# A change to a kernel

A Trainium2 kernel in Tile for eight cores. Each change is traced through the code before it is run; then its result is given, and at the end why.

## The inputs

From the reference program:

~~~python
D_MODEL = 2048
BATCH = 1
SEQ = 256
DEPTH = 1
CTX_LEN = 256
GRID_W = 64
N_BRANCH = 4
BRANCH_W = D_MODEL // N_BRANCH
GROUP_W = 128
N_GROUPS = BRANCH_W // GROUP_W
N_IN_SLICES = 8
IN_W = N_IN_SLICES * BRANCH_W
POOL_WINDOWS = (2, 4, 8, 16)
CHUNK = 128
CONV_W = 4
LRU_C = 8.0
NA_HEADS = N_GROUPS
NA_HEAD_DIM = GROUP_W
NA_WIN_R = 8
NA_WIN_C = 16
D_FF = -(-(8 * D_MODEL) // (3 * 256)) * 256
EPS = 1e-6
NEG_INF = -1e30
kernel_name = "hybrid_pool_sgu_rglru_natten_gated_merge"
_drawn_inputs = setup_float32
def setup_float32(seed: int = 0) -> dict:
    key = jax.random.key(0)
    ks = jax.random.split(key, 32)
    f32 = jnp.float32
    D = D_MODEL
    def nrm(k, shape, std):
        return jax.random.normal(k, shape, f32) * std
    a_c = jax.random.uniform(ks[21], (DEPTH, 2, BRANCH_W), f32, 0.9, 0.999)
    a_base = a_c ** (1.0 / LRU_C)
    return {
        "x": nrm(ks[0], (BATCH, SEQ, D), 1.0),
        "c": nrm(ks[1], (BATCH, D), 1.0),
        "ctx": nrm(ks[2], (BATCH, CTX_LEN, D), 1.0),
        "c_ctx": nrm(ks[3], (D,), 1.0),
        "w_mod": nrm(ks[4], (DEPTH, D, 6 * D), 0.5 * D ** -0.5),
        "b_mod": nrm(ks[5], (DEPTH, 6 * D), 0.02),
        "g_mix": 1.0 + nrm(ks[6], (DEPTH, D), 0.02),
        "g_ffn": 1.0 + nrm(ks[7], (DEPTH, D), 0.02),
        "g_final": 1.0 + nrm(ks[8], (D,), 0.02),
        "w_in": nrm(ks[9], (DEPTH, D, IN_W), D ** -0.5),
        "w_pool": nrm(ks[10], (DEPTH, N_GROUPS, GROUP_W, GROUP_W), GROUP_W ** -0.5),
        "pool_scale": 1.0 + nrm(ks[11], (DEPTH, BRANCH_W), 0.1),
        "gmlp_ln_g": 1.0 + nrm(ks[12], (DEPTH, BRANCH_W), 0.02),
        "w_sp": nrm(ks[13], (DEPTH, N_GROUPS, CHUNK, CHUNK), CHUNK ** -0.5),
        "b_sp": 1.0 + nrm(ks[14], (DEPTH, N_GROUPS, CHUNK), 0.1),
        "conv_w": nrm(ks[15], (DEPTH, CONV_W, BRANCH_W), CONV_W ** -0.5),
        "conv_b": nrm(ks[16], (DEPTH, BRANCH_W), 0.02),
        "w_rg": nrm(ks[17], (DEPTH, 2, N_GROUPS, GROUP_W, GROUP_W), GROUP_W ** -0.5),
        "b_rg": nrm(ks[18], (DEPTH, 2, BRANCH_W), 0.1),
        "w_ig": nrm(ks[19], (DEPTH, 2, N_GROUPS, GROUP_W, GROUP_W), GROUP_W ** -0.5),
        "b_ig": nrm(ks[20], (DEPTH, 2, BRANCH_W), 0.1),
        "lru_lam": jnp.log(a_base) - jnp.log1p(-a_base),
        "rpb": nrm(ks[22], (DEPTH, NA_HEADS, 2 * NA_WIN_R - 1, 2 * NA_WIN_C - 1), 0.1),
        "w_branch": nrm(ks[23], (DEPTH, N_BRANCH, BRANCH_W, D), BRANCH_W ** -0.5),
        "w_gate": nrm(ks[24], (DEPTH, D, N_BRANCH, D), D ** -0.5),
        "w_out": nrm(ks[25], (DEPTH, D, D), D ** -0.5),
        "w_ffn_gate": nrm(ks[26], (DEPTH, D, D_FF), D ** -0.5),
        "w_ffn_up": nrm(ks[27], (DEPTH, D, D_FF), D ** -0.5),
        "w_ffn_down": nrm(ks[28], (DEPTH, D_FF, D), D_FF ** -0.5),
    }
def setup_float32(seed=0):
    import zlib
    import numpy as np
    out = dict(_drawn_inputs(seed))
    spreads = {}
    factors = {'g_mix': 5.79,
     'g_ffn': 33.597,
     'g_final': 23.021,
     'pool_scale': 14.576,
     'gmlp_ln_g': 67.16,
     'b_sp': 14.015,
     'b_rg': 23.971,
     'b_ig': 20.673,
     'rpb': 200.0,
     'conv_b': 10.387}
    for name, (base, spread) in spreads.items():
        noise = np.random.default_rng([zlib.crc32(name.encode()), seed]).standard_normal(out[name].shape)
        drawn = base * np.exp(spread * noise) if base else spread * noise
        out[name] = __import__('jax').numpy.asarray(drawn.astype(out[name].dtype))
    for name, factor in factors.items():
        out[name] = (out[name] * factor).astype(out[name].dtype)
    return out
def setup_inputs():
    return {k: jnp.asarray(v).astype(jnp.bfloat16) for k, v in setup_float32(0).items()}
~~~

## The kernel

This version passes the check below. Parts that the changes do not touch are left out, as marked.

~~~python
from contextlib import ExitStack
from concourse import mybir
import concourse.bass as bass
AF = mybir.ActivationFunctionType
OP = mybir.AluOpType
BF = mybir.dt.bfloat16
F32 = mybir.dt.float32
ET = mybir.EngineType
AX = ("core_a", "core_b", "hbm")
GX = ("core_a", "core_b")
G8 = [list(range(8))]
EPS = 1e-6
NEG = -1e30
FB = 704
def input_shard_spec():
    return {
        "ctx": (None, AX, None),
        "w_gate": (None, None, None, AX),
        "w_branch": (None, None, None, AX),
        "w_out": (None, None, AX),
        "w_ffn_gate": (None, None, AX),
        "w_ffn_up": (None, None, AX),
# ... lines 23 to 37 left out
def kernel(tc, ins, outs):
    nc = tc.nc
    V, S, PE, PL, SP = nc.vector, nc.scalar, nc.tensor, nc.gpsimd, nc.sync
    es = ExitStack()
    with es:
# ... lines 43 to 46 left out
        def bank(dt=F32):
            return psp.tile([128, 512] if dt == F32 else [128, 1024], dt, name="ps", tag="ps")
        hx = keep.tile([128, 8, 516], BF, name="hx")
        cx = keep.tile([128, 8, 512], BF, name="cx")
        m1g = keep.tile([128, 8, 4, 2], F32, name="m1g")
        m2g = keep.tile([128, 8, 4], F32, name="m2g")
        stg = keep.tile([128, 8, 4], F32, name="stg")
        ag = [keep.tile([128, 8, 6 + h, 128], BF, name=f"ag{h}") for h in range(2)]
# ... lines 55 to 61 left out
        incs = {}
        def send(i, dst, src, a2a=False):
            pat = "R p S f -> S p R f" if a2a else "R p f -> S p R f"
            if len(dst.shape) == 4:
                dst = dst.rearrange("p r a b -> p r (a b)")
            kw = {"rearrange": pat} if a2a else {"repeat": pat}
            incs[i] = (cc.remote_dma_broadcast_einops(dst, src, remote_sem=cc.sems[i], **kw), dst)
        def wait(i):
            inc, dst = incs[i]
            cc.wait_inc(cc.sems[i], inc, acquire=[dst])
# ... lines 72 to 75 left out
        xcn = ring.tile([128, 2, 2048], BF, name="rg", tag="rg")
        xc, xn = xcn[0:64, 0, :], xcn[0:64, 1, :]
        S.dma_start(out=xcn[32:64, 0, :], in_=ins["ctx"][0])
        vr1 = keep.tile([48, 128], BF, name="vr1")
        S.dma_start(out=vr1[0:16, :], in_=rows(ins["c"][0]))
        S.dma_start(out=vr1[16:32, :], in_=rows(ins["c_ctx"][:]))
        S.dma_start(out=vr1[32:48, :], in_=rows(ins["g_mix"][0]))
        ident = keep.tile([128, 128], BF, name="ident")
# ... lines 84 to 86 left out
        epst = keep.tile([128, 1], F32, name="epst")
        V.memset(epst[:], EPS)
        ones = keep.tile([128, 128], BF, name="ones")
        V.memset(ones[:], 1.0)
        tab = keep.tile([128, 3, 8], F32, name="tab")
# ... lines 92 to 96 left out
        cv = keep.tile([128, 3, 1], F32, name="cv")
        V.tensor_copy(cv[:], tab[:, :, bass.ds(pv, 1)])
        hw, hh, fl = cv[:, 0, :], cv[:, 1, :], cv[:, 2, :]
        vr2 = keep.tile([26, 128], BF, name="vr2")
        vr4 = keep.tile([8, 128], BF, name="vr4")
        vr3 = keep.tile([4, 128], BF, name="vr3")
        VC1 = keep.tile([128, 48], F32, name="VC1")
        VC2 = keep.tile([128, 38], F32, name="VC2")
        tiny = keep.tile([128, 2], F32, name="tiny")
        scr = keep.tile([1, 128], BF, name="scr")
        with tc.manual_schedule(engines={ET.PE, ET.SP, ET.Pool, ET.DVE, ET.Activation}):
            nthr = [0]
            def hold(ap):
                i = nthr[0]
                nthr[0] += 1
                SP.dma_start(out=scr[0:1, i * 2:i * 2 + 2], in_=ap[0:1, 0:2])
            hist = []
            def load(out, in_, probe, depth=3):
                if len(hist) >= depth and len(hist) % 2 == 0:
                    hold(hist[-depth])
                SP.dma_start(out=out, in_=in_)
                hist.append(probe)
            wgd = ins["w_gate"][0].rearrange("(k p) n c -> p k n c", p=128)
            gw = [ring.tile([128, 16, 256], BF, name="rg", tag="rg")]
# ... lines 121 to 125 left out
            for i in range(2):
                w = ring.tile([128, 8, 512], BF, name="rg", tag="rg")
# ... lines 128 to 134 left out
            T = st(1) * 1536 + st(2) * 512 + st(4) * 1536 + st(5) * 512 - st(7) * 1024
# ... lines 136 to 142 left out
            ss = keep.tile([64, 4], F32, name="ss")
            CUT = 1152
            S.activation(xn[:, 0:CUT], xc[:, 0:CUT], AF.Square, accum_out=ss[:, 0:1])
            V.tensor_tensor_reduce(xn[:, CUT:2048], xc[:, CUT:2048], xc[:, CUT:2048], 1.0, 0.0, OP.mult, OP.add, ss[:, 1:2])
            V.tensor_tensor(ss[:, 2:3], ss[:, 0:1], ss[:, 1:2], op=OP.add)
            S.activation(ss[:, 3:4], ss[:, 2:3], AF.Sqrt, scale=1.0 / 2048, bias=epst[0:64, :])
            V.reciprocal(ss[:, 3:4], ss[:, 3:4])
            for q in range(2):
                V.tensor_scalar(xn[:, q * 1024:q * 1024 + 1024], xc[:, q * 1024:q * 1024 + 1024], ss[:, 3:4], None, op0=OP.mult)
            pst = bank(BF)
            PE.transpose(pst[:, 0:48], vr1[:, :], ident[0:48, 0:48])
            V.tensor_copy(VC1[:], pst[:, 0:48])
            th32 = p1.tile([128, 32], F32, name="th32")
            S.activation(th32[:], VC1[:, 0:32], AF.Tanh, scale=0.5)
            pb = bank(BF)
            for k in range(16):
                PE.transpose(pb[:, k * 64:k * 64 + 64], xn[:, k * 128:k * 128 + 128], ident[0:64, 0:64])
            pbv = pb[:].rearrange("p (k s t) -> p k s t", k=16, s=2)
            xs = p1.tile([128, 16, 32], BF, name="xs", tag="sel")
            cs_ = p1.tile([128, 16, 32], BF, name="cs_", tag="cs")
            V.tensor_copy(xs[:], pbv[:, :, 0, :])
            send(0, hx[:, :, 0:512], xs[:].rearrange("p a b -> p (a b)"))
            sc = keep.tile([128, 2, 16], BF, name="sc")
            V.scalar_tensor_tensor(sc[:].rearrange("p a b -> p (a b)"), th32[:], 1.0, VC1[:, 0:32], op0=OP.add, op1=OP.mult)
            S.activation(tiny[:, 1:2], epst[:], AF.Sqrt)
            hold(xs[0:1, 0, 0:16])
            wf = p1.tile([128, 16, 2, FB], BF, name="wf")
            win_d = ins["w_in"][0].rearrange("(k p) c -> p k c", p=128)
            winw = wf[:].rearrange("p k u c -> p (k u c)")[:, 0:8192].rearrange("p (k c) -> p k c", k=16)
            def load_win(k0, k1):
                for c, off in ((0, offP), (256, offQ)):
                    SP.dma_start(out=winw[:, k0:k1, c:c + 256], in_=win_d[:, k0:k1, bass.ds(off, 256)])
            load_win(0, 4)
            m1 = p1.tile([128, 4, 2], F32, name="m1")
            negI = p1.tile([128, 128], BF, name="negI")
# ... lines 178 to 181 left out
            D = p1.tile([128, 2, 128], F32, name="D", tag="D")
            PL.iota(D[:], pattern=[[128, 2], [-1, 128]], base=0, channel_multiplier=1,
                    allow_small_or_imprecise_dtypes=True)
            tt = p1.tile([128, 128], F32, name="tt", tag="tt")
            PL.iota(tt[:], pattern=[[1, 128]], base=0, channel_multiplier=0, allow_small_or_imprecise_dtypes=True)
            zc = p1.tile([128, 2, 260], BF, name="zc", tag="zc")
# ... lines 188 to 199 left out
            V.scalar_tensor_tensor(m1[:], pm[:, 0:8].rearrange("p (a b) -> p a b", b=2), 0.5,
                                   VC2[:, 34:38].unsqueeze(2).broadcast_to([128, 4, 2]), op0=OP.mult, op1=OP.add)
            send(1, m1g[:].rearrange("p r a b -> p r (a b)"), m1[:].rearrange("p a b -> p (a b)"))
            hold(m1[:].rearrange("p a b -> p (a b)").bitcast(BF))
            load_win(4, 8)
            load_win(8, 12)
            load_win(12, 16)
            xo = p1.tile([128, 2, 256], BF, name="xo", tag="lsum")
            SP.dma_start(out=xo[:], in_=ins["x"][0].rearrange("(t p) d -> p t d", p=128)[:, :, bass.ds(pd * 256, 256)])
            wpool = p1.tile([128, 128], BF, name="wpool")
            wsp = p1.tile([128, 128], BF, name="wsp")
            wrg = p1.tile([128, 128], BF, name="wrg")
            wig = p1.tile([128, 128], BF, name="wig")
            bspb = p1.tile([128, 128], BF, name="bspb")
            biasT = p1.tile([128, 4, 64], BF, name="biasT")
            def load256(view):
                w = ring.tile([128, 16, 256], BF, name="rg", tag="rg")
                for q in range(2):
                    load(w[:, q * 8:q * 8 + 8, :], view[:, q * 8:q * 8 + 8, :], w[0:1, q * 8, 0:16])
                return w
# ... lines 220 to 224 left out
            hT = p1.tile([128, 16, 256], BF, name="hT", tag="hT")
            cT = p1.tile([128, 16, 256], BF, name="cT", tag="cT")
            A1 = p1.tile([128, 2, 16], F32, name="A1")
# ... lines 228 to 230 left out
            def modulate(s, ks):
                src, dst = ((hx, hT), (cx, cT))[s]
                for k in ks:
                    o_ = dst[:, k, :].rearrange("p (r t) -> p r t", r=8)
                    i_ = src[:, :, k * 32:k * 32 + 32]
                    bias = m1g[:, k // 4, k % 4, s:s + 1]
                    if k % 3 == 2 and (s == 0 or k > 8):
                        S.activation(o_, i_, AF.Identity, scale=A1[:, s, k:k + 1], bias=bias)
                    else:
                        V.tensor_scalar(o_, i_, A1[:, s, k:k + 1], bias, op0=OP.mult, op1=OP.add)
            modulate(0, range(16))
            S.copy(cs_[:], pbv[:, :, 1, :])
            send(2, cx[:], cs_[:].rearrange("p a b -> p (a b)"))
            wait(2)
            hold(cs_[0:1, 0, 0:16])
# ... lines 246 to 252 left out
            hoff = p1.tile([128, 3], F32, name="hoff")
# ... lines 254 to 258 left out
            cnt = p1.tile([128, 128], F32, name="cnt", tag="cnt")
            rcn = p1.tile([128, 128], F32, name="rcn", tag="rcn")
            lo = p1.tile([128, 128], F32, name="lo", tag="lo")
# ... lines 262 to 265 left out
            bm = p1.tile([128, 2, 128], F32, name="bm", tag="bm")
            band = p1.tile([128, 2, 128], BF, name="band")
            be = p1.tile([128, 2, 128], F32, name="be", tag="be")
            V.tensor_scalar(bm[:], D[:], hoff[:, 1:2], None, op0=OP.is_ge)
            V.scalar_tensor_tensor(bm[:], D[:], hw, bm[:], op0=OP.is_lt, op1=OP.mult)
            V.scalar_tensor_tensor(be[:], D[:], 0.0, cnt[:].unsqueeze(1).broadcast_to([128, 2, 128]), op0=OP.is_equal, op1=OP.mult)
            V.tensor_tensor(band[:], bm[:], be[:], op=OP.subtract)
            dg = p1.tile([128, 4, 128], BF, name="dg", tag="dg")
            for i in range(4):
                V.tensor_scalar(dg[:, i, :], ident[:], VC2[:, 24 + i:25 + i], None, op0=OP.mult)
            lk = p1.tile([128, 3], F32, name="lk")
            S.activation(lk[:, 0:1], VC2[:, 31:32], AF.Softplus, scale=-1.0)
            V.tensor_scalar(lk[:, 0:1], lk[:, 0:1], -4.0, None, op0=OP.mult)
            V.tensor_scalar(lk[:, 1:3], VC2[:, 29:31], 0.5, None, op0=OP.mult)
# ... lines 280 to 286 left out
            sx = p1.tile([128, 2, 2, 2, 2, 128], BF, name="sx", tag="b4")
# ... lines 288 to 294 left out
            V.tensor_copy(sxv[:, :, 1], sxv[:, :, 0])
            send(3, rx, sx[:].rearrange("p a b h t c -> p (a b h) (t c)"), a2a=True)
            hold(sx[0:1, 1, 1, 1, 1, 0:16])
            gw.append(load256(wgd[:, :, 1, :]))
            gw.append(ring.tile([128, 16, 256], BF, name="rg", tag="rg"))
# ... lines 300 to 306 left out
            st6 = p1.tile([128, 2, 6], F32, name="st6")
            mv = p1.tile([128, 2, 2], F32, name="mv")
# ... lines 309 to 312 left out
            V.reciprocal(mv[:, :, 1], mv[:, :, 1])
            send(15, stg[:], mv[:].rearrange("p a b -> p (a b)"))
            for rr in range(2):
                bt = biasT[rr * 64:rr * 64 + 64]
# ... lines 317 to 320 left out
            gth = keep.tile([128, 4, 2, 256], BF, name="gth")
            gstate = [0, None]
            def fill(m):
                for _ in range(m):
                    i = gstate[0]
                    if i == 128:
                        return
                    n, cb, k = i // 32, i // 16 % 2, i % 16
                    if k == 0:
                        gstate[1] = bank()
                    PE.matmul(gstate[1][:, 0:256], gw[n][:, k, cb * 128:cb * 128 + 128], hT[:, k, :], start=k == 0, stop=k == 15)
                    if k == 15:
                        S.activation(gth[:, n, cb, :], gstate[1][:, 0:256], AF.Tanh, scale=0.5)
                    gstate[0] += 1
            wait(3)
# ... lines 336 to 343 left out
            sel = p1.tile([128, 3, 2, 128], BF, name="sel", tag="sel")
            hv = p1.tile([128, 3, 128], BF, name="hv")
            uq = p1.tile([128, 256], BF, name="uq", tag="uq")
            cs = p1.tile([128, 3, 2, 128], BF, name="cs", tag="cs")
            stl = p1.tile([128, 2], F32, name="stl")
            sq = p1.tile([128, 2, 2, 2, 2, 128], BF, name="sq", tag="c4")
# ... lines 350 to 352 left out
            V.tensor_copy(sq[:, 1].rearrange("p g h t c -> p (g h t c)"), sq[:, 0].rearrange("p g h t c -> p (g h t c)"))
            send(5, rc, sq[:].rearrange("p x g h t c -> p (x g h) (t c)"), a2a=True)
            V.tensor_copy(sel[:].rearrange("p k t c -> p k (t c)"), rx[:, bass.ds(g3, 3), :])
            wait(5)
# ... lines 357 to 362 left out
            ssw = [ring.tile([128, 8, 512], BF, name="rg", tag="rg") for _ in range(2)]
            def load_ss(k0, k1):
                w = ssw[k0 // 8][:, k0 % 8:k0 % 8 + k1 - k0, :]
                load(w, wmod[:, k0:k1, bass.ds(pd * 512 + 6144, 512)], w[0:1, 0, 0:16])
# ... lines 367 to 374 left out
            kT = p1.tile([128, 512], BF, name="kT", tag="kT")
            qT = p1.tile([128, 128], BF, name="qT")
            zv = p1.tile([128, 512], BF, name="zv", tag="zv")
            wspT = p1.tile([128, 128], BF, name="wspT")
            uT = p1.tile([128, 128], BF, name="uT")
            gl = p1.tile([128, 256], BF, name="gl", tag="gl")
            glh = p1.tile([128, 2, 256], BF, name="glh")
            lg = p1.tile([128, 256], BF, name="lg", tag="lg")
            gq = p1.tile([128, 256], F32, name="gq")
            nmx = p1.tile([128, 3], F32, name="nmx")
            pr = p1.tile([128, 512], BF, name="pr", tag="pr")
            prT = p1.tile([128, 4, 128], BF, name="prT", tag="prT")
            ys = p1.tile([128, 640], BF, name="ys", tag="ys")
            sg = p1.tile([128, 128], F32, name="sg", tag="tt")
            po = p1.tile([128, 128], BF, name="po")
            lrA = p1.tile([128, 4, 512], F32, name="lrA", tag="cT")
            lrB = p1.tile([128, 4, 512], F32, name="lrB", tag="lrB")
            thr, thi, t2, aa = (lrA[:, i, :] for i in range(4))
            av, sqt, hf, hbk = (lrB[:, i, :] for i in range(4))
            X, C = slice(256, 512), slice(0, 256)
            def conv(s, w):
                for i in range(4):
                    PE.matmul(pz[:, w], dg[:, i, :], zc[:, s, i:i + 256], start=i == 0, stop=i == 3)
                S.activation(zv[:, w], pz[:, w], AF.Identity, bias=VC2[:, 28:29])
            def lru_gates(w):
                PE.matmul(pR[:, w], wrg[:], zv[:, w], start=True, stop=True)
                PE.matmul(pI[:, w], wig[:], zv[:, w], start=True, stop=True)
                S.activation(thr[:, w], pR[:, w], AF.Tanh, scale=0.5, bias=lk[:, 1:2])
                S.activation(av[:, w], thr[:, w], AF.Exp, scale=lk[:, 0:1], bias=lk[:, 0:1])
                S.activation(t2[:, w], thr[:, w], AF.Tanh, scale=lk[:, 0:1], bias=lk[:, 0:1])
                S.activation(thi[:, w], pI[:, w], AF.Tanh, scale=0.5, bias=lk[:, 2:3])
            def lru_v(w):
                V.tensor_tensor(aa[:, w], av[:, w], av[:, w], op=OP.mult)
                V.scalar_tensor_tensor(aa[:, w], aa[:, w], 1.0, t2[:, w], op0=OP.add, op1=OP.mult)
# ... lines 409 to 451 left out
            V.scalar_tensor_tensor(thi[:, X], thi[:, X], 1.0, zv[:, X], op0=OP.add, op1=OP.mult)
            V.tensor_reduce(nmx[:, 0:1], pS[:], axis=mybir.AxisListType.X, op=OP.max, negate=True)
            lru_gates(C)
            V.tensor_scalar(gq[:], gq[:], 0.044715, 1.0, op0=OP.mult, op1=OP.add)
            V.tensor_tensor(gq[:], gq[:], lg[:], op=OP.mult)
            lru_v(C)
            S.activation(pr[:], pS[:], AF.Exp, bias=nmx[:, 0:1], accum_out=nmx[:, 1:2])
            S.activation(gq[:], gq[:], AF.Tanh, scale=0.7978845608028654)
            V.scalar_tensor_tensor(thi[:, C], thi[:, C], 1.0, zv[:, C], op0=OP.add, op1=OP.mult)
            for w in (C, X):
                S.activation(sqt[:, w], aa[:, w], AF.Sqrt, scale=-1.0)
            V.reciprocal(nmx[:, 2:3], nmx[:, 1:2])
            V.tensor_scalar(pr[:], pr[:], nmx[:, 2:3], None, op0=OP.mult)
# ... lines 465 to 476 left out
            S.copy(prT[:].rearrange("p a b -> p (a b)"), pP[:, 0:512])
            S.activation(ys[:, 256:384], pY[:, 128:256], AF.Copy, scale=VC2[:, 32:33])
            V.scalar_tensor_tensor(thi[:, C], thi[:, C], 0.5, sqt[:, C], op0=OP.mult, op1=OP.mult)
            V.tensor_tensor_scan(hbk[:, 0:256][:, ::-1], av[:, 0:256][:, ::-1], thi[:, 0:256][:, ::-1], 0.0, op0=OP.mult, op1=OP.add)
# ... lines 481 to 490 left out
            V.tensor_tensor(ys[:, 384:640], hf[:, X], hbk[:, X], op=OP.add)
            send(4, yg, ys[:])
            fgd = ins["w_ffn_gate"][0].rearrange("(k p) c -> p k c", p=128)
            fud = ins["w_ffn_up"][0].rearrange("(k p) c -> p k c", p=128)
            wfl = [((0, 256), u, k0, k1) for u, k0, k1 in ((0, 0, 4), (0, 4, 8), (1, 0, 8), (0, 8, 16), (1, 8, 16))]
            wfl += [((256, 704), u, q * 8, q * 8 + 8) for q in range(2) for u in range(2)]
            def load_wf(n, free=True):
                for _ in range(n):
                    (c0, c1), u, k0, k1 = wfl.pop(0)
                    o_, i_ = wf[:, k0:k1, u, c0:c1], (fgd, fud)[u][:, k0:k1, c0:c1]
                    if free:
                        SP.dma_start(out=o_, in_=i_)
                    else:
                        load(o_, i_, wf[0:1, k0, u, c0:c0 + 16])
# ... lines 505 to 507 left out
            wo = ring.tile([128, 16, 256], BF, name="rg", tag="rg")
            def load_wo(k0, k1):
                load(wo[:, k0:k1, :], ins["w_out"][0].rearrange("(k p) c -> p k c", p=128)[:, k0:k1, :], wo[0:1, k0, 0:16])
            load_wo(0, 8)
            fill(128)
            xoT = keep.tile([128, 2, 256], BF, name="xoT")
# ... lines 514 to 518 left out
            lsum = p1.tile([128, 4, 256], BF, name="lsum", tag="lsum")
            ygv = yg.rearrange("p (g d) f -> p g d f", d=2)
            gfb = keep.tile([128, 256], BF, name="gfb")
            SP.dma_start(out=gfb[:], in_=ins["g_final"][bass.ds(pd * 256, 256)].partition_broadcast(128))
            def merge(h):
                prod = p1.tile([128, 2, 2, 2, 128], F32, name="prod", tag="b4")
                md = p1.tile([128, 2, 128], BF, name="md", tag=f"md{h}")
# ... lines 526 to 539 left out
                V.tensor_tensor(md[:], prod[:, 0, 0], prod[:, 1, 0], op=OP.add)
                send(6 + h, mgg[h], md[:].rearrange("p a b -> p (a b)"))
                hold(md[0:1, 0, 0:16])
                if h == 0:
# ... lines 544 to 547 left out
            def mod2(ks):
                for k in ks:
                    for j in range(4):
                        PE.matmul(pm2[:, j:j + 1], ssw[k // 8][:, k % 8, j * 128:j * 128 + 128], sc[:, 0, k:k + 1],
                                  start=k == 0 and j == 0, stop=k == 15 and j == 3)
# ... lines 553 to 559 left out
            merge(1)
            mod2(range(15, 16))
            m2 = p1.tile([128, 4], F32, name="m2")
            V.scalar_tensor_tensor(m2[:], pm2[:, 0:4], 0.5, VC2[:, 16:20], op0=OP.mult, op1=OP.add)
            send(8, m2g[:], m2[:])
            pm1b = bank()
            for j in range(2):
                for k in range(16):
                    PE.matmul(pm1b[:, j:j + 1], g1w[:, k, j * 128:j * 128 + 128], sc[:, 0, k:k + 1], start=k == 0, stop=k == 15)
            gt1 = p1.tile([128, 2], F32, name="gt1")
            V.scalar_tensor_tensor(gt1[:], pm1b[:, 0:2], 0.5, VC2[:, 20:22], op0=OP.mult, op1=OP.add)
            V.tensor_scalar(gt1[:], gt1[:], 0.5, None, op0=OP.mult)
            wm = bank()
            for _ in range(8):
                PE.matmul(wm[:], ident[:], wb[:, 0:2, :].rearrange("p a b -> p (a b)"), start=True, stop=True)
            xm = [p1.tile([128, 2, 128], BF, name=f"xm{h}") for h in range(2)]
            def outproj(h):
                pq = bank()
                for q in range(2):
                    for cb in range(2):
                        for kb in range(q * 8, q * 8 + 8):
                            PE.matmul(pq[:, cb * 128:cb * 128 + 128], wo[:, kb, cb * 128:cb * 128 + 128],
                                      mgg[h][:, kb // 2, kb % 2, :], start=kb == 0 and cb == 0, stop=kb == 15 and cb == 1)
                for cb in range(2):
                    V.scalar_tensor_tensor(xm[h][:, cb, :], pq[:, cb * 128:cb * 128 + 128], gt1[:, cb:cb + 1],
                                           xoT[:, cb, h * 128:h * 128 + 128], op0=OP.mult, op1=OP.add)
                send(9 + h, xg[h], xm[h][:].rearrange("p a b -> p (a b)"))
                hold(xm[h][0:1, 1, 0:16])
                load_wf(1)
            wait(6)
            wait(7)
            outproj(0)
            outproj(1)
            for i in (8, 9, 10):
                wait(i)
            m2f = m2g[:].rearrange("p a b -> p (a b)")
            A2 = p1.tile([128, 16], F32, name="A2")
            V.scalar_tensor_tensor(A2[:], m2f[:, 16:32], 1.0, VC2[:, 0:16], op0=OP.add, op1=OP.mult)
            load_wf(5, False)
            wdt = [ring.tile([128, 16, 256], BF, name="rg", tag="rg") for _ in range(3)]
            g2w = ring.tile([128, 16, 256], BF, name="rg", tag="rg")
            wd5 = p1.tile([128, 4, 256], BF, name="wd5")
            fdd = ins["w_ffn_down"][0].rearrange("(r f) c -> r f c", f=FB)
            def load_g2(q):
                load(g2w[:, q * 8:q * 8 + 8, :], wmod[:, q * 8:q * 8 + 8, bass.ds(pd * 256 + 10240, 256)], g2w[0:1, q * 8, 0:16], 4)
            for r in range(8):
                i, o = divmod(r, 3)
                if r >= 6:
                    load_g2(r - 6)
                load(wdt[i][:, o * 5:o * 5 + 5, :], fdd[r, 0:640, :].rearrange("(j p) c -> p j c", p=128), wdt[i][0:1, o * 5, 0:16], 4)
            for e in range(2):
                SP.dma_start(out=wd5[e * 64:e * 64 + 64], in_=fdd[:, 640:704, :].rearrange("(r e) p c -> p r e c", e=2)[:, :, e, :])
            wft = p1.tile([128, 16, 2, 64], BF, name="wft", tag="hT")
            bgu = p1.tile([128, 12], F32, name="bgu")
            act = [p1.tile([128, 6, 128], BF, name=f"act{h}", tag=("lsum", "ys")[h]) for h in range(2)]
            xA = [p1.tile([128, 16, 130], BF, name=f"xA{h}", tag=t) for h, t in ((0, "lrB"), (1, "cT"))]
            rB = [p1.tile([128, 128], F32, name=f"rB{h}", tag=("tt", "cnt")[h]) for h in range(2)]
            sqr = [None, None]
            def ffn_in(h):
                V.tensor_copy(xA[h][:, :, 128:129], m2f[:, 0:16].unsqueeze(2))
                for k in range(16):
                    V.tensor_scalar(xA[h][:, k, 0:128], xg[h][:, k // 2, k % 2, :], A2[:, k:k + 1], None, op0=OP.mult)
                sqr[h] = p1.tile([128, 8, 256], BF, name="sqr", tag=("c4", "b4")[h])
                S.activation(sqr[h][:], xg[h].rearrange("p r a b -> p r (a b)"), AF.Square)
                PL.tensor_tensor(sqr[h][:, 0:4], sqr[h][:, 0:4], sqr[h][:, 4:8], op=OP.add)
            pjk = {}
            def ffn_pair(j0, h, kh):
                if kh == 0:
                    for j in (j0, j0 + 1):
                        pjk[h, j] = bank()
                for u in range(2):
                    for k in range(kh * 8, kh * 8 + 8):
                        for j in (j0, j0 + 1):
                            PE.matmul(pjk[h, j][:, u * 256:u * 256 + 129], wf[:, k, u, j * 128:j * 128 + 128], xA[h][:, k, 0:129],
                                      start=k == 0 and u == 0, stop=k == 15 and u == 1)
            def ffn_four(h, kh):
                if kh == 0:
                    pjk[h, 4] = bank()
                for u in range(2):
                    for k in range(kh * 8, kh * 8 + 8):
                        PE.matmul(pjk[h, 4][:, u * 256:u * 256 + 129], wf[:, k, u, 512:640], xA[h][:, k, 0:129],
                                  start=k == 0 and u == 0, stop=k == 15 and u == 1)
            def row_scale(g):
                pr2 = bank()
                for k in range(8):
                    PE.matmul(pr2[:, 0:128], ones[:], sqr[g][:, k // 2, k % 2 * 128:k % 2 * 128 + 128], start=k == 0, stop=k == 7)
                S.activation(rB[g][:], pr2[:, 0:128], AF.Sqrt, scale=1.0 / 2048, bias=epst[:])
                V.reciprocal(rB[g][:], rB[g][:])
            def ffn_up(h, js):
                for j in js:
                    pp = pjk[h, j] if j < 5 else bank()
                    if j == 4:
                        ffn_four(h, 1)
                    if j == 5:
                        for k in range(16):
                            PE.matmul(pp[:, 0:129], wft[:, k].rearrange("p u c -> p (u c)"), xA[h][:, k, 0:129],
                                      start=k == 0, stop=k == 15)
                    t1 = p1.tile([128, 2, 128], F32, name="t1", tag=("D", "bm")[j % 2])
                    s1 = p1.tile([128, 128], F32, name="s1", tag=("rcn", "lo")[j % 2])
                    if j < 5:
                        ppv = pp[:].rearrange("p (u t) -> p u t", u=2)
                        if h == 0:
                            V.tensor_copy(bgu[:, 2 * j:2 * j + 2], ppv[:, :, 128])
                        V.tensor_tensor(t1[:], ppv[:, :, 0:128], rB[h][:].unsqueeze(1).broadcast_to([128, 2, 128]), op=OP.mult)
                        S.activation(s1[:], t1[:, 0], AF.Silu, bias=bgu[:, 2 * j:2 * j + 1])
                        V.scalar_tensor_tensor(act[h][:, j, :], t1[:, 1], bgu[:, 2 * j + 1:2 * j + 2], s1[:], op0=OP.add, op1=OP.mult)
                    else:
                        for u in range(2):
                            ps_ = slice(u * 64, u * 64 + 64)
                            if h == 0:
                                V.tensor_copy(bgu[0:64, 10 + u:11 + u], pp[ps_, 128:129])
                            V.tensor_tensor(t1[0:64, u], pp[ps_, 0:128], rB[h][ps_], op=OP.mult)
                        S.activation(s1[0:64], t1[0:64, 0], AF.Silu, bias=bgu[0:64, 10:11])
                        V.scalar_tensor_tensor(s1[0:64], t1[0:64, 1], bgu[0:64, 11:12], s1[0:64], op0=OP.add, op1=OP.mult)
                        V.tensor_scalar(act[h][0:64, 5, :], s1[0:64], hoff[0:64, 2:3], None, op0=OP.mult)
                        V.tensor_scalar(act[h][64:128, 5, :], s1[0:64], hh[0:64], None, op0=OP.mult)
            gate = p1.tile([1, 2, 2], BF, name="gate")
            xmt, gtb = [], p1.tile([128, 256], F32, name="gtb", tag="zc")
            def residual_rows(h):
                pt = bank(BF)
                for cb in range(2):
                    PE.transpose(pt[:, cb * 128:cb * 128 + 128], xm[h][:, cb, :], ident[:])
                t = p1.tile([128, 256], BF, name="xmt", tag=("gl", "lg")[h])
                S.copy(t[:], pt[:, 0:256])
                xmt.append(t)
            ffn_in(0)
            ffn_in(1)
            ffn_pair(0, 0, 0)
            ffn_pair(0, 1, 0)
            row_scale(0)
            def send_act(i, h, q):
                send(i, ag[h][:, :, q * 2:q * 2 + 2, :], act[h][:, q * 2:q * 2 + 2, :].rearrange("p a b -> p (a b)"))
                wait(i)
            def gt2_mm(pm3, ks):
                for k in ks:
                    for j in range(2):
                        PE.matmul(pm3[:, j:j + 1], g2w[:, k, j * 128:j * 128 + 128], sc[:, 0, k:k + 1],
                                  start=k == 0 and j == 0, stop=k == 15 and j == 1)
            def gt2_rows(pm3):
                g2c = p1.tile([128, 2], F32, name="g2c")
                gt2 = p1.tile([128, 2, 128], BF, name="gt2")
                V.scalar_tensor_tensor(g2c[:], pm3[:, 0:2], 0.5, VC2[:, 22:24], op0=OP.mult, op1=OP.add)
                V.tensor_copy(gt2[:], g2c[:].unsqueeze(2).broadcast_to([128, 2, 128]))
                return gt2
            for q in range(3):
                if q == 1:
                    ffn_pair(2, 0, 0)
                    ffn_pair(2, 1, 0)
                    for h in range(2):
                        ffn_four(h, 0)
                for h in range(2):
                    if q < 2:
                        ffn_pair(q * 2, h, 1)
                    if q == 0 and h == 0:
                        row_scale(1)
                    if q == 2 and h == 1:
                        for j in (4, 5):
                            ffn_up(h, (j,))
                            if j == 4:
                                PL.tensor_copy(gate[:], g2w[0:1, 8:16:4, 0:2])
                            send({4: 19, 5: 21}[j], ag[h][:, :, j, :], act[h][:, j, :])
                            wait({4: 19, 5: 21}[j])
                    else:
                        ffn_up(h, range(q * 2, q * 2 + 2))
                        send_act((11, 12, 16, 17, 18)[q * 2 + h], h, q)
                    if q == 0 and h == 1:
                        for u in range(2):
                            PL.tensor_copy(wft[:, :, u, :], wf[:, :, u, 640:704])
            residual_rows(0)
            residual_rows(1)
            S.activation(tiny[:, 0:1], epst[:], AF.Sqrt)
            ob = ring.tile([128, 2, 8, 256], BF, name="rg", tag="rg")
            so = [p1.tile([128, 2, 130], BF, name=f"so{h}") for h in range(2)]
            sm = [p1.tile([128, 4], F32, name=f"sm{h}") for h in range(2)]
            tls = [None, None]
            def down_a(h, cs, o_, rs, jp):
                for r, j in [(r, j) for r in rs for j in (2 * jp, 2 * jp + 1)]:
                    PE.matmul(o_, ag[h][:, r, j, :], wdt[r // 3][:, r % 3 * 5 + j, cs], start=r == 0 and j == 0, stop=False)
            def down_4(h, cs, o_, rs=range(8)):
                for r in rs:
                    PE.matmul(o_, ag[h][:, r, 4, :], wdt[r // 3][:, r % 3 * 5 + 4, cs], start=False, stop=False)
            def down_5(h, cs, o_):
                if h == 0:
                    for r in range(4):
                        PE.matmul(o_, tls[h][:, r, :], wd5[:, r, cs], start=False, stop=r == 3)
                else:
                    for r in range(8):
                        PE.matmul(o_, ag[h][:, r, 5, :], wd5[:, r // 2, cs], start=False, stop=r == 7)
            def tail_sum(h):
                tls[h] = p1.tile([128, 4, 128], BF, name="tl", tag=("pr", "prT")[h])
                agv = ag[h][:, :, 0:6, :].rearrange("p (r e) j t -> p r e j t", e=2)
                V.tensor_tensor(tls[h][:], agv[:, :, 0, 5, :], agv[:, :, 1, 5, :], op=OP.add)
            xn_ = [p1.tile([128, 256], F32, name="xn2", tag=("zv", "kT")[h]) for h in range(2)]
            jk_ = [p1.tile([128, 256], F32, name="jk", tag=("be", "dg")[h]) for h in range(2)]
            fos = [[fo0[:, :, c * 130:c * 130 + 130] for c in range(2)], fo]
            def finish_rows(h, c, po_, i):
                cs = slice(c * 128, c * 128 + 128)
                xn, jk = xn_[h][:, cs], jk_[h][:, cs]
                V.tensor_tensor(xn, po_, gtb[:, cs], op=OP.mult)
                V.tensor_tensor(xn, xn, xmt[h][:, cs], op=OP.add)
                S.activation(jk, xn, AF.Square, accum_out=sm[h][:, 2 + c:3 + c])
                V.tensor_tensor(so[h][:, c, 0:128], xn, gfb[:, cs], op=OP.mult)
                S.activation(so[h][:, c, 128:130], sm[h][:, 2 + c:3 + c].broadcast_to([128, 2]), AF.Copy, scale=0.5)
                send(i, fos[h][c], so[h][:, c, :])
                wait(i)
            def scale(h):
                parts = fos[h]
                for c in range(2):
                    V.tensor_reduce(sm[h][:, c:c + 1], parts[c][:, :, 128:130], axis=mybir.AxisListType.XY, op=OP.add)
                    if c == 0:
                        V.tensor_scalar(sm[h][:, 0:1], sm[h][:, 0:1], 1.0 / 2048, EPS, op0=OP.mult, op1=OP.add)
                S.activation(sm[h][:, 1:2], sm[h][:, 1:2], AF.Sqrt, scale=1.0 / 2048, bias=sm[h][:, 0:1])
                V.reciprocal(sm[h][:, 1:2], sm[h][:, 1:2])
                obv = ob[:, h].rearrange("p r (c f) -> p r c f", c=2)
                for q in range(2):
                    rs_ = slice(q * 4, q * 4 + 4)
                    V.tensor_scalar(obv[:, rs_, 0, :], parts[0][:, rs_, 0:128], sm[h][:, 1:2], None, op0=OP.mult)
                    if q == 0:
                        V.tensor_scalar(obv[:, rs_, 1, :], parts[1][:, rs_, 0:128], sm[h][:, 1:2], None, op0=OP.mult)
                    else:
                        S.activation(obv[:, rs_, 1, :], parts[1][:, rs_, 0:128], AF.Copy, scale=sm[h][:, 1:2])
                    SP.dma_start(out=outs[0][0, h * 128:h * 128 + 128, q * 1024:q * 1024 + 1024], in_=ob[:, h, rs_, :].rearrange("p a b -> p (a b)"))
            C0, C1 = slice(0, 128), slice(128, 256)
            pds = [[bank()[:, 0:128] for _ in range(2)] for _ in range(2)]
            def down_all(rs):
                for jp in range(2):
                    for h in range(2):
                        for c, w in enumerate((C0, C1)):
                            down_a(h, w, pds[h][c], rs, jp)
            down_all(range(5))
            down_all(range(5, 6))
            pm3 = bank()
            gt2_mm(pm3, range(8))
            down_all(range(6, 7))
            gt2_mm(pm3, range(8, 16))
            gt2 = gt2_rows(pm3)
            tail_sum(0)
            for c, w in enumerate((C0, C1)):
                down_4(0, w, pds[0][c], range(7))
            pgt = bank()
            for cb in range(2):
                PE.matmul(pgt[:, cb * 128:cb * 128 + 128], gt2[:, cb, :], ident[:], start=True, stop=True)
            S.copy(gtb[:], pgt[:, 0:256])
            down_all(range(7, 8))
            for c, w in enumerate((C0, C1)):
                down_4(0, w, pds[0][c], range(7, 8))
            for h in range(2):
                if h == 1:
                    for c, w in enumerate((C0, C1)):
                        down_4(1, w, pds[1][c])
                for c, w in enumerate((C0, C1)):
                    down_5(h, w, pds[h][c])
                    finish_rows(h, c, pds[h][c], ((13, 22), (14, 20))[h][c])
            hold(so[1][0:1, 1, 128:130])
            scale(0)
            scale(1)
~~~

## The check

Each version is built for the chip and then run in the instruction-level simulator with its race detector on. The run must end, and the outputs must be finite and agree with the reference within bounds. A version can fail by a data race, a semaphore race, a deadlock, NaN or inf, wrong values, a read of memory that it has not written, or a refusal by the build. The simulator fills memory that was never written with NaN and refuses most reads of bytes that still belong to an earlier tile. Tile gives a tile its slot at its first write; tiles of one tag take their slots in the order in which the code first writes them, while other ready work may be reordered; a deadlock over slots is found when the kernel is built.

## Change 1, to the kernel above

~~~diff
--- before.py
+++ after.py
@@ -757,15 +757,14 @@
                 xn, jk = xn_[h][:, cs], jk_[h][:, cs]
                 V.tensor_tensor(xn, po_, gtb[:, cs], op=OP.mult)
                 V.tensor_tensor(xn, xn, xmt[h][:, cs], op=OP.add)
-                S.activation(jk, xn, AF.Square, accum_out=sm[h][:, 2 + c:3 + c])
+                S.activation(jk, xn, AF.Square, accum_out=so[h][:, c, 128:130].bitcast(F32))
                 V.tensor_tensor(so[h][:, c, 0:128], xn, gfb[:, cs], op=OP.mult)
-                S.activation(so[h][:, c, 128:130], sm[h][:, 2 + c:3 + c].broadcast_to([128, 2]), AF.Copy, scale=0.5)
-                send(i, fos[h][c], so[h][:, c, :])
+                send(i, fos[h][c].bitcast(F32), so[h][:, c, :].bitcast(F32))
                 wait(i)
             def scale(h):
                 parts = fos[h]
                 for c in range(2):
-                    V.tensor_reduce(sm[h][:, c:c + 1], parts[c][:, :, 128:130], axis=mybir.AxisListType.XY, op=OP.add)
+                    V.tensor_reduce(sm[h][:, c:c + 1], parts[c][:, :, 128:130].bitcast(F32), axis=mybir.AxisListType.XY, op=OP.add)
                     if c == 0:
                         V.tensor_scalar(sm[h][:, 0:1], sm[h][:, 0:1], 1.0 / 2048, EPS, op0=OP.mult, op1=OP.add)
                 S.activation(sm[h][:, 1:2], sm[h][:, 1:2], AF.Sqrt, scale=1.0 / 2048, bias=sm[h][:, 0:1])
~~~

### Trace

1. The diff, hunk by hunk.
 - `finish_rows`: the Square's `accum_out` moves from `sm[h][:, 2 + c:3 + c]` to `so[h][:, c, 128:130].bitcast(F32)`.
 - The ScalarE Copy with `scale=0.5` that wrote `so[h][:, c, 128:130]` is removed.
 - `send(i, fos[h][c], so[h][:, c, :])` becomes a send with both sides bitcast to F32.
 - `scale`: the `tensor_reduce` input becomes `parts[c][:, :, 128:130].bitcast(F32)`; semaphores 13, 22, 14, 20 keep their numbers.

2. Shapes and alignment. `so[h]` is `[128, 2, 130]` BF, 260 bytes per c. Columns 128:130 start at byte c*260 + 256, so 256 and 516, both multiples of 4. The bitcast view is `[128, 1]` F32, which fits `accum_out`. The Trainium skill's SBUF page asks that an operand start at a multiple of its element size; that holds if the tile base is aligned, and slots are padded to 32-byte units or coarser. The operand is legal.

3. Does the bitcast accept a sliced view? `so[h][:, c, :]` has a unit inner step and 130 elements, giving 65 F32. `so[h][:, c, 128:130]` has 2, giving 1. The kernel already bitcasts a sent tile the other way in `hold(m1[:]...bitcast(BF))`, on a view with a unit inner step. For the narrowing to half the count, the outer steps must be even: the partition step of `so[h]` is 260 elements, giving 130 words; c*130 offset gives 65. Both are whole.

4. The destination: `fos = [[fo0[:, :, c * 130:c * 130 + 130] for c in range(2)], fo]`. For h=0 the slice is `[128, 8, 130]` with inner count 130; offset c*130 elements is 260 bytes, divisible by 4. The R step of `fo0` is at least 260 elements, since both c blocks fit; if it is 260, it gives 130 words. For h=1, `fo[c]` has the same use in `parts[c][:, :, 128:130]`. The declarations of `fo0` and `fo` lie in lines left out, so their base offset and steps are unseen. Could `fo` be a view into a BF tile at an odd offset? The printed lines do not show it; nothing points to an odd one, since all widths involved are even.

5. `send` on F32: `len(dst.shape) == 4` is false, as bitcast keeps three dims, and the pattern is `"R p f -> S p R f"` with f = 65. F32 sends already exist: `send(8, m2g[:], m2[:])` and `send(15, stg[:], ...)`. Source `[128, 65]`, destination `[128, 8, 65]`: counts match. The byte total stays 260 per partition per sender, and the increment that `wait(i)` uses comes from the same call's return.

6. `wait(i)` acquires `[dst]`, now the F32 view of `fos[h][c]`. Does a later reader through the BF view still see this as its writer? `scale` reads `parts[rs_, 0:128]` as BF and `128:130` as F32. Tile tracks accesses by tile and bytes; a bitcast view keeps its tensor, as with `hold(m1...bitcast(BF))`, where the hold is to follow the write through another dtype. A dependency by byte range covers 0..260 in either dtype.

7. Order on the source. VectorE writes `so[..., 0:128]` after the ScalarE Square writes `so[..., 128:130]` bytes; ranges are disjoint. Is the send held for both? It reads all 65 words, so RAW edges go to both writers, one on DVE, one on ACT. The removed Copy had been ACT's last write before the send; now the Square is, and its accumulator output carries an ordinary dependency. `hold(so[1][0:1, 1, 128:130])` reads the BF bytes of the sum, written by the Square now. That DMA copies 4 bytes as two bf16 into `scr`; those are halves of an F32. Could the low half look like NaN in bf16? A bf16 of exponent all ones is possible when mantissa bits 7 to 14 are all set, on one chance in 256, but `scr` is read by nothing printed, and a DMA copy without cast computes nothing. The same applies to the payload: it travels as F32, so a value of two packed bf16 in 0:128 might be an odd F32, yet a same-dtype copy moves bits.

8. Values. Before: each partial was written twice as 0.5*s in bf16 and XY summed over 8 senders × 2, giving the sum of s. After: one F32 s per sender, `[128, 8, 1]` reduced over XY gives the same sum, with less rounding. The factor 0.5 and the doubling cancel together, so removing both is consistent. `sm[h][:, 0:1]` for c=0 then becomes sum/2048 + EPS, and c=1 goes into Sqrt with scale 1/2048: total mean + EPS. Right.

9. Leftover names: `sm[h][:, 2:4]` now has no writer; its readers were the removed Copy only. `scale` touches columns 0 and 1, both written first. No unwritten read follows.

10. Does the accumulator add onto old bytes in `so`? The same form with `ss[:, 0:1]` starts from unwritten memory, so `accum_out` overwrites. Two c passes have distinct words.

11. Weighing. The riskiest access is the F32 view of `fos[h][c]` received by the remote write and re-read as BF and F32. The matching 65-word shapes, 4-byte offsets and byte-based tracking close it as far as the printed lines reach; the unseen declarations of `fo0` and `fo` are the remainder. The forecast is a pass.

Verdict before the run: it passes the check (chance of passing: 85 in 100).

### Result

The version passed the check.

## Why change 1 passed

A near version produced NaN or inf:

~~~text
concourse.bass_interp.WorkerFailure: Worker process crashed during simulation: 1 (exit code 1), 3 (exit code 1), 4 (exit code 1), 5 (exit code 1), 6 (exit code 1), 7 (exit code 1)
Worker 1 raised bass_rust.NonfiniteError: so1_1697 has 1 nan elements, 0.006009615384615385%
(The other workers' errors are in this exception's `raised`, and on stderr.)
~~~

From that version to this one:

~~~diff
--- before.py
+++ after.py
@@ -760,5 +760,5 @@
                 S.activation(jk, xn, AF.Square, accum_out=so[h][:, c, 128:130].bitcast(F32))
                 V.tensor_tensor(so[h][:, c, 0:128], xn, gfb[:, cs], op=OP.mult)
-                send(i, fos[h][c], so[h][:, c, :])
+                send(i, fos[h][c].bitcast(F32), so[h][:, c, :].bitcast(F32))
                 wait(i)
             def scale(h):
~~~

The easiest place to break is the send of the sum. `accum_out=so[h][:, c, 128:130].bitcast(F32)` puts one fp32 word into a bf16 tile. Read as bf16, that word's low half takes its exponent from mantissa bits 14 to 7. When those eight bits are all ones the half is inf or NaN, although the sum is finite.

The near version has the same Square but sends `so[h][:, c, :]` as bf16. Its message is `so1_1697 has 1 nan elements, 0.006009615384615385%`. One part in 16640 is that percentage, and 128 × 130 = 16640, the size of one sent block. The message does not name the instruction, but the only differing line is the send, and no other printed operand on `so[1]` covers 16640 elements, so the read flagged is the send's source.

With `send(i, fos[h][c].bitcast(F32), so[h][:, c, :].bitcast(F32))` the block is 65 fp32 words. The last is the finite sum, and each of the others pairs two bf16 values, non-finite only if its upper bf16 is. `scale` reads the sum back through the same F32 view. Eight words replace sixteen bf16 values scaled by 0.5, so the total is the same apart from the bf16 rounding that is gone.

The rule, that moved elements are tested for finiteness in the operand's dtype, is read from the message's element count and from the pass of the F32 send.

On a chip. No chip run of this version is shown, and a pass in the simulator leaves that open.

The trace in hindsight. The forecast was right. Steps 2 to 5 and 8 decided it: aligned views, 65 words on both sides, equal sums. No fact in the steps is false outright, but a ground in step 7 does not hold: it found the one-in-256 pattern, but closed the `hold` with "a DMA copy without cast computes nothing". It closed the payload in the same way, with "a same-dtype copy moves bits". The near run's bf16 send is such a copy, and it shows that a pure move can still be refused over such a pattern; the trace never named the bitcast send as the line that prevents it. The passing version still has `hold(so[1][0:1, 1, 128:130])` as bf16; it raised nothing here, but whether that read is tested, or its values were merely harmless, is not shown. Step 4 rested on the left-out declarations of `fo0` and `fo`; the pass settles that doubt, and step 6's.

To carry over. When an fp32 value is packed into a bf16 tile, check every later operand over those bytes, pure moves included, for the dtype it uses: the simulator can report NaN in a half-word of a finite number.
